# A change to a kernel

A Trainium2 kernel in raw Bass. Each change is traced through the code before it is run; then its result is given, and at the end why.

## The inputs

From the reference program:

~~~python
D_MODEL = 1024
BATCH = 1
SEQ = 512
DEPTH = 2
DEC_BATCH = 8
DEC_SEQ = 8
PAST_LEN = 2048
PAGE_SIZE = 128
N_MIXERS = 2
N_ATTN_LAYERS = (DEPTH + N_MIXERS - 1) // N_MIXERS
N_REC_LAYERS = DEPTH // N_MIXERS
N_HEADS = 16
QK_NOPE = 64
QK_ROPE = 32
V_HEAD = 64
Q_LORA = 512
KV_LORA = 256
ROPE_THETA = 10000.0
SOFTMAX_SCALE = (QK_NOPE + QK_ROPE) ** -0.5
Q_BLOCK = 128
LRU_WIDTH = D_MODEL
N_LRU_BLOCKS = 8
LRU_BLOCK = LRU_WIDTH // N_LRU_BLOCKS
LRU_C = 8.0
REC_CONV_W = 4
D_FF = 3 * D_MODEL
FFN_CONV_W = 3
EPS = 1e-6
kernel_name = "hybrid_mla_rglru_convffn_step"
~~~

The reference program's inputs, by name, type and shape:

~~~text
x_prompt: float32 [1, 512, 1024]
x_sample: float32 [8, 8, 1024]
cache_ckv: float32 [1, 160, 128, 256]
cache_krope: float32 [1, 160, 128, 32]
page_table: int32 [8, 16]
state_lru_h: float32 [1, 8, 1024]
state_lru_conv: float32 [1, 8, 3, 1024]
state_ffn_conv: float32 [2, 8, 2, 3072]
norm_mix: float32 [2, 1024]
norm_ffn: float32 [2, 1024]
attn_w_down: float32 [1, 1024, 800]
attn_g_q_lora: float32 [1, 512]
attn_w_uq: float32 [1, 512, 1536]
attn_g_kv_lora: float32 [1, 256]
attn_g_qn: float32 [1, 64]
attn_g_qr: float32 [1, 32]
attn_g_kn: float32 [1, 64]
attn_g_kr: float32 [1, 32]
attn_w_uk: float32 [1, 256, 16, 64]
attn_w_uv: float32 [1, 256, 16, 64]
attn_w_o: float32 [1, 1024, 1024]
rec_w_in: float32 [1, 1024, 2048]
rec_conv_w: float32 [1, 4, 1024]
rec_conv_b: float32 [1, 1024]
rec_w_a: float32 [1, 8, 128, 128]
rec_b_a: float32 [1, 8, 128]
rec_w_i: float32 [1, 8, 128, 128]
rec_b_i: float32 [1, 8, 128]
rec_lambda: float32 [1, 1024]
rec_w_out: float32 [1, 1024, 1024]
ffn_w_up: float32 [2, 1024, 6144]
ffn_conv_w: float32 [2, 3, 3072]
ffn_conv_b: float32 [2, 3072]
ffn_w_down: float32 [2, 3072, 1024]
~~~

## The kernel

This version passes the check below. Parts that the changes do not touch are left out, as marked.

~~~python
from contextlib import ExitStack
import concourse.bass as bass
from concourse import mybir
F32 = mybir.dt.float32
F32R = mybir.dt.float32r
I32 = mybir.dt.int32
BF16 = mybir.dt.bfloat16
ALU = mybir.AluOpType
ACT = mybir.ActivationFunctionType
AX = mybir.AxisListType
P = 128
D = 1024
DC = D // P
TP, NB, TS = 512, 8, 8
TN = NB * TS
T = TP + TN
HT = T // 2
NH, DN, DR, DV = 16, 64, 32, 64
QL, KL = 512, 256
HQ = NH * TS
PAGES, PAGE = 16, 128
SEQ_BLOCKS = PAGES + 1
# ... lines 23 to 50 left out
A_UK, A_CKV, A_OT, A_V, A_QC, A_P = 0, 5120, 8576, 13184, XN, AP_
# ... lines 52 to 56 left out
def build(nc, I, O):
    with ExitStack() as ctx:
        def sb(name, shape, dt=F32):
            return ctx.enter_context(nc.sbuf_tensor(name, shape, dt))
        def sem(name):
            return ctx.enter_context(nc.semaphore(name))
# ... lines 63 to 73 left out
        snew = sb("snew", [P, NB, HQ])
# ... lines 75 to 79 left out
        ps = ctx.enter_context(nc.psum_tensor("ps", [P, 8, 512], F32))
        def area(off, *dims, dt=F32):
            n = 1
            for d in dims:
                n *= d
            if dt is F32:
                v = arena[:, off:off + n]
            else:
                v = nc.alloc_sbuf_tensor_at(f"split_{off}_{n}", [P, n], dt, offset=arena_at + 4 * off)[:]
            if len(dims) == 2:
                return v.rearrange("p (a b) -> p a b", a=dims[0])
            if len(dims) == 3:
                return v.rearrange("p (a b c) -> p a b c", a=dims[0], b=dims[1])
            if len(dims) == 4:
                return v.rearrange("p (a b c d) -> p a b c d", a=dims[0], b=dims[1], c=dims[2])
            return v
# ... lines 96 to 121 left out
        def load_tile(sp, t, src, it=0):
# ... lines 123 to 127 left out
        def split_hi(act, t, it=0):
# ... lines 129 to 131 left out
            act.copy(whi[:, t % RING, :], raw[:, t % RING, :]).then_inc(w_hi, 1)
        def split_lo(pool, t, it=0):
# ... lines 134 to 136 left out
        def product(pe, out, wh, wl, xh, xl, first, last):
            for o, a, b in zip(out, xh, xl):
                pe.matmul(o, wh, a, start=first, stop=False)
# ... lines 140 to 147 left out
        def tile_product(pe, t, a, xh, xl, it=0, at=0, kn=8, ready=None, part=None):
# ... lines 149 to 159 left out
        def ones_product(pe, bank, m, src, first=True, last=True, n=P):
            for i in range(2):
                mm = pe.matmul(ps[0:n, bank + i, 0:HT], m, src[:, i * HT:(i + 1) * HT], start=first, stop=last)
# ... lines 163 to 210 left out
        def add_x(dve, t, d, it=0):
# ... lines 212 to 214 left out
        def x_added(eng, t, it=0):
            eng.wait_ge(acc_free[t % 2], (t + AOFF) // 2 + 1 + 2 * it)
        s_id, s_cst, s_nat, s_small = sem("s_id"), sem("s_cst"), sem("s_nat"), sem("s_small")
        s_x = [sem(f"s_x{i}") for i in range(5)]
# ... lines 219 to 226 left out
        def load_x(sp, i):
            if i < 4:
                sp.dma_start(xin[:, i, :], I["x_prompt"][0, i * P:(i + 1) * P, :]).then_inc(s_x[i], 16)
            else:
                sp.dma_start(xin[0:TN, 4, :], I["x_sample"].rearrange("b t d -> (b t) d")).then_inc(s_x[4], 16)
# ... lines 232 to 256 left out
        def transpose_inputs(pe):
# ... lines 258 to 263 left out
            for i in range(XTOK):
                n = P if i < 4 else TN
                pe.wait_ge(s_x[i], 16)
# ... lines 267 to 281 left out
        def input_squares(act):
            for i in range(XTOK):
                n = P if i < 4 else TN
                act.wait_ge(s_x[i], 16)
# ... lines 286 to 372 left out
        def down_high(act, c):
            act.wait_ge(d_f, c + 1)
            act.copy(cq_hi[:, c, :] if c < 4 else ckv_hi[:, c - 4, :], down_dst(c)).then_inc(d_hi, 1)
# ... lines 376 to 443 left out
        def rows_kept(act, a, g):
            act.wait_ge(on_ps, g + 1)
            b = 2 * (a % 2)
            act.copy(onat[:, 2 * g:2 * g + 2, :], ps[:, b:b + 2, 0:KL + DR]).then_inc(acc_free[a % 2], 1)
# ... lines 448 to 456 left out
        qc = area(A_QC, NH, T)
# ... lines 458 to 467 left out
        def load_uq(sp, t):
            sp.wait_ge(w_used, t - RING + 1)
            w = I["attn_w_uq"][0].rearrange("(k p) (h e) -> p k h e", p=P, e=DN + DR)
            for j in range(2):
                c = UQ_CHUNK[UQ_TILE.index(t) + j]
                for k in range(4):
                    dst = raw[:, t % 4, (4 * j + k) * P:(4 * j + k + 1) * P]
# ... lines 475 to 478 left out
                    sp.dma_start(dst.rearrange("p (h e) -> p h e", e=e), src).then_inc(w_loaded[t % 4], 16)
# ... lines 480 to 485 left out
        def uk_high(act, k):
            t = UK0 + k
            act.wait_ge(w_loaded[t % RING], loaded(t))
            act.copy(uk[:, 0, k, 0:768], raw[:, t % RING, 0:768])
            act.copy(uk[:, 0, k, 896:1152], raw[:, t % RING, 768:1024]).then_inc(w_hi, 1)
# ... lines 491 to 504 left out
        def uk_turned(act, k, a):
# ... lines 506 to 509 left out
            act.copy(wukT[:, :, k * P:(k + 1) * P], ps[:, b:b + 2, :].rearrange("p a (j n) -> p (a j) n", n=P))\
# ... lines 511 to 638 left out
        qs = area(A_P + 2048, NH, TN)
# ... lines 640 to 642 left out
        vals = area(A_V, 4, D)
# ... lines 644 to 699 left out
        def value_kept(eng, copy, i, s):
            eng.wait_ge(v_ps, i + 1)
            copy(vals[:, i // 2, (i % 2) * 512:(i % 2 + 1) * 512], ps[:, V_BANK[i], :]).then_inc(s, 1)
        def head_turn(v, j):
            k, odd = j // 2, j % 2
            return v[:, k, :, :].rearrange("p b (h o t) -> p b h o t", o=2, t=TS)[:, :, :, odd, :]
        def values_dve(dve):
# ... lines 707 to 709 left out
            dve.tensor_copy(snew[DN:DN + DR, :, :].rearrange("p b (h t) -> p b h t", h=NH),
# ... lines 711 to 735 left out
        def values_act(act):
# ... lines 737 to 739 left out
            value_kept(act, act.copy, 0, v_act)
            value_kept(act, act.copy, 1, v_act)
            uq_done(act, 11)
            key_root(act, 0)
            value_kept(act, act.copy, 4, v_act)
            value_kept(act, act.copy, 5, v_act)
            for j in range(4):
                act.wait_ge(qa_ps, j + 1)
                for b in range(NB):
                    ins = act.copy(head_turn(qabs[0], j)[:, b],
# ... lines 750 to 761 left out
        UNITS = 4 * NH
# ... lines 763 to 829 left out
        def prompt_pe(pe):
# ... lines 831 to 849 left out
            attend(pe, NH - 1)
        def prompt_act(act):
            for u in range(UNITS + LAG):
# ... lines 853 to 864 left out
                if u >= LAG:
# ... lines 866 to 868 left out
                    if qb == 0 and h >= 2:
                        act.wait_ge(p_o, h - 1)
                    act.copy(pT[:, h % 2, 0:qb + 1, qb * P:(qb + 1) * P],
                             ps[:, 2 + v % 2, 0:(qb + 1) * P].rearrange("p (k q) -> p k q", q=P)).then_inc(p_tev, 1)
        def prompt_dve(dve):
            for u in range(UNITS + 1):
                if u < UNITS:
                    h, qb = divmod(u, 4)
                    n = (qb + 1) * P
                    dve.wait_ge(p_s, u + 1)
                    if u >= 4:
                        dve.wait_ge(p_exp, u - 3)
                    dve.tensor_reduce(cols[:, u % 4:u % 4 + 1], ps[:, u % 2, 0:n], AX.X, ALU.max, negate=True)\
                       .then_inc(p_max, 1)
                if u >= 1:
                    v = u - 1
                    m = (v % 4 + 1) * P
                    dve.wait_ge(p_exp, v + 1)
                    dve.reciprocal(cols[:, 8 + v % 4:9 + v % 4], cols[:, 4 + v % 4:5 + v % 4]).then_inc(p_inv, 1)
                    dve.wait_ge(p_inv, v + 1)
                    dve.tensor_scalar(pr[v % 4][:, 0:m], pr[v % 4][:, 0:m], cols[:, 8 + v % 4:9 + v % 4], None,
                                      ALU.mult).then_inc(p_ok, 1)
                if u < UNITS:
                    if u % 8 == 1 and h // 2 < 7:
                        key_evacuate(dve, h // 2 + 1)
                    if u % 8 == 6 and h // 2 < 7:
                        key_norm(dve, h // 2 + 1)
                    if u % 8 == 7 and u >= 15:
                        outputs(dve, u // 8 - 1)
                    if u in (32, UNITS - 1):
                        new_block(dve, 0 if u == 32 else 1)
                    if u == 32:
                        dve.memset(cpg[:, 0:PAGES, KL:KL + 1], 1.0).then_inc(s_init, 1)
            outputs(dve, 7)
        def outputs(dve, j):
            dve.wait_ge(p_o, 2 * j + 2)
            if j == 0:
                dve.wait_ge(s_onat, 64)
            dve.tensor_copy(oT[:, j, 0:TP], ps[:, 6, :]).then_inc(p_oev, 1)
        def new_block(dve, g):
            dve.wait_ge(p_n, 8 * g + 8)
            for b in range(NB):
                ins = dve.tensor_tensor(snew[0:TN, b, g * 64:(g + 1) * 64].rearrange("p (h t) -> p h t", h=8),
                                        ps[0:TN, 7, :].rearrange("p (h b t) -> p b h t", h=8, b=NB)[:, b],
                                        nmask[:, b * TS:(b + 1) * TS].unsqueeze(1).to_broadcast([TN, 8, TS]), ALU.add)
            ins.then_inc(p_nev, 1)
        cpg = area(A_QC, 2 * PAGES, 260)
        s_all = [area(A_P + i * SEQ_BLOCKS * HQ, SEQ_BLOCKS, HQ) for i in range(2)]
        a_sb = [area(A_P + 2 * SEQ_BLOCKS * HQ + i * 512, 4, HQ) for i in range(2)]
        sqk = area(A_P + 2 * SEQ_BLOCKS * HQ + 1024, 2, 1024)
        ctxT = area(A_CKV, 2, NH, TN)
        ct_hi = area(A_CKV + 2048, 5, P, dt=F32R)
        ct_lo = area(A_CKV + 2048 + 5 * P, 5, P, dt=F32R)
        krp = sb("krp", [P, 8, DR])
        krT = sb("krT", [3 * DR, 2, P], F32R)
        qr_s = sb("qr_s", [3 * DR, 2, HQ], F32R)
        ssq = sb("ssq", [P, 2, 4 * NH])
        cx = area(A_V, KL)
# ... lines 927 to 938 stand in the diff
        g_ln, g_rs, g_s1, g_s = sem("g_ln"), sem("g_rs"), sem("g_s1"), sem("g_s")
        q_hi, q_lo = sem("q_hi"), sem("q_lo")
        x_max, x_mt, x_m, x_dg, x_mb, x_sub, x_exp, x_ctx, x_inv, x_cx, x_ct, x_cev = (
            sem("x_max"), sem("x_mt"), sem("x_m"), sem("x_dg"), sem("x_mb"), sem("x_sub"), sem("x_exp"),
            sem("x_ctx"), sem("x_inv"), sem("x_cx"), sem("x_ct"), sem("x_cev"))
        s_init = sem("s_init")
        def first(b):
            return isinstance(b, int) and b == 0
        def page_load(sp, b, par, i, free):
            page = sp.value_load(pt[0:1, bass.ds(b * PAGES + i, 1)], min_val=0, max_val=I["cache_ckv"].shape[1] - 1)
            src = I["cache_ckv"][0][bass.ds(page, 1), :, :].rearrange("a p c -> p (a c)")
            if free and i in (0, 2):
                sp.wait_ge(t_ps, b * PAGES + i // 2 - 3)
            elif (free and i >= 4) or i >= 8 or (par and not free):
                sp.wait_ge(t_ps, b * PAGES + i - 6)
            sp.dma_start(cpg[:, par * PAGES + i, 0:KL], src).then_inc(pg_in[i % 8], 16)
            src = I["cache_krope"][0][bass.ds(page, 1), :, :].rearrange("a p c -> p (a c)")
            sp.dma_start(krp[:, i % 8, :], src).then_inc(pg_in[i % 8], 16)
        def turn(pe, b, par, i):
            for j in range(1 if i % 4 else 4):
                pe.wait_ge(pg_in[(i + j) % 8], 32 * (b * 2 + i // 8 + 1))
            if i >= 2 or not first(b):
                pe.wait_ge(t_lo, b * PAGES + i - 1)
            bank = 3 + i % 2
            for k in range(2):
                mm = pe.transpose(ps[:, bank, k * P:(k + 1) * P], cpg[:, par * PAGES + i, k * P:(k + 1) * P], ident)
            if i % 4 == 0:
                mm = pe.transpose(ps[:, bank, 2 * P:3 * P],
                                  krp[:, i % 8:i % 8 + 4, :].rearrange("p a b -> p (a b)"), ident)
            mm.then_inc(t_ps, 1)
        def ct(v, i):
            at = 3 * (i % 2)
            return v[:, at:at + (3 if i % 4 == 0 else 2), :]
        def ct_all(v, i):
            return ct(v, i).rearrange("p a b -> p (a b)")
        def rope_rows(v, i):
            return f32(v[DR * (i % 4):DR * (i % 4 + 1), 2, :])
        def page_products(pe, b, par, i):
            pe.wait_ge(t_lo, b * PAGES + i + 1)
            later = i >= 1 or not first(b)
            if i == 0:
                pe.wait_ge(q_hi, b + 1)
                pe.wait_ge(q_lo, b + 1)
            c0 = [0, 384, 768 if par else 896]
            for j in range(3):
                if later:
                    pe.wait_ge(kb_sq, 3 * (b * PAGES + i) - 2 + j)
                    if j == 2:
                        pe.wait_ge(a_ev, b * PAGES + i)
                col = slice(c0[j], c0[j] + 384)
                for k in range(2):
                    pe.matmul(ps[:, j, 0:384], ct(ct_hi, i)[:, k, :], uk[:, 0, k, col], start=(k == 0), stop=False)
                    pe.matmul(ps[:, j, 0:384], ct(ct_hi, i)[:, k, :], uk[:, 1, k, col], start=False, stop=False)
                    mm = pe.matmul(ps[:, j, 0:384], ct(ct_lo, i)[:, k, :], uk[:, 0, k, col], start=False,
                                   stop=(k == 1))
                mm.then_inc(kb_mm, 1)
# ... lines 995 to 1002 stand in the diff
            if i == 3:
                pe.wait_ge(x_max, b + 1)
                pe.wait_ge(x_cev, b + 1)
                pe.transpose(ps[:, 7, 0:P], mx, ident).then_inc(x_mt, 1)
            if i == 5:
                pe.wait_ge(x_dg, b + 1)
# ... lines 1009 to 1015 stand in the diff
                    rhs = cpg[:, par * PAGES + k, 0:KL + 1] if k < PAGES else cnat[:, :]
                    mm = pe.matmul(ps[:, 7, 0:KL + 1], s_all[par][0:n, k, :], rhs, start=(k == 0),
                                   stop=(k == SEQ_BLOCKS - 1))
                if i == 13:
                    mm.then_inc(x_ctx, 1)
            if i == 15:
                pe.wait_ge(x_cx, b + 1)
                for k in range(2):
                    mm = pe.transpose(ps[:, 7, k * P:(k + 1) * P], cx[:, k * P:(k + 1) * P], ident)
                mm.then_inc(x_ct, 1)
        def seq_pe(pe, b, par, tail, last):
            for i in range(PAGES):
                if i < PAGES - 1:
                    turn(pe, b, par, i + 1)
                elif not last:
                    turn(pe, b + 1, 1 - par, 0)
                page_products(pe, b, par, i)
                if tail:
                    tail_pe(pe, b - 1, 1 - par, i)
        def hi_act(act, b, par, i):
            act.wait_ge(t_ps, b * PAGES + i + 1)
            if i >= 2 or not first(b):
# ... lines 1038 to 1051 stand in the diff
            act.activation(v, v, ACT.Ln, bias=EPS, scale=1.0 / DN).then_inc(g_ln, 1)
            act.wait_ge(g_ln, b * 4 + g + 1)
            act.activation(v, v, ACT.Exp, scale=-0.5).then_inc(g_rs, 1)
        def query_act(act, b, par, first):
            if not first:
                act.wait_ge(b_mm, PAGES * (b - 1))
            rope = snew[DN:DN + DR, bass.ds(b, 1), :].rearrange("p a q -> p (a q)")
            act.copy(qr_s[0:DR, par, :], rope)
            act.copy(qr_s[2 * DR:3 * DR, par, :], rope)
            c0 = 768 if par else 1152
            act.copy(uk[:, 0, :, c0:c0 + P], f32(qabs[0][:, :, bass.ds(b, 1), :]).rearrange("p k a q -> p k (a q)"))\
               .then_inc(q_hi, 1)
        def query_dve(dve, b, par, first):
            if not first:
                dve.wait_ge(kb_mm, 3 * PAGES * (b - 1))
                dve.wait_ge(b_mm, PAGES * (b - 1))
                dve.wait_ge(x_ctx, b - 1)
            c0 = 768 if par else 1152
            dve.tensor_copy(uk[:, 1, :, c0:c0 + P], f32(qabs[1][:, :, bass.ds(b, 1), :]).rearrange("p k a q -> p k (a q)"))
            dve.wait_ge(q_hi, b + 1)
            dve.tensor_tensor(qr_s[DR:2 * DR, par, :], snew[DN:DN + DR, bass.ds(b, 1), :].rearrange("p a q -> p (a q)"),
                              f32(qr_s[2 * DR:3 * DR, par, :]), ALU.subtract)
            dve.tensor_copy(s_all[par][0:TN, PAGES, :], snew[0:TN, bass.ds(b, 1), :].rearrange("p a q -> p (a q)"))\
# ... lines 1075 to 1080 stand in the diff
                    hi_act(act, b, par, i + 1)
                elif not last:
                    hi_act(act, b + 1, 1 - par, 0)
                for j in range(3):
                    act.wait_ge(kb_mm, 3 * (b * PAGES + i) + j + 1)
                    if j == 0 and (i >= 2 or not first(b)):
                        act.wait_ge(sq_ok, b * PAGES + i - 1)
                    if j < 2:
                        dst, src = sqk[:, i % 2, j * 384:(j + 1) * 384], ps[:, j, 0:384]
# ... lines 1090 to 1099 stand in the diff
            act.activation(v, v, ACT.Exp).then_inc(x_exp, 1)
        def lo_dve(dve, b, par, i):
            dve.wait_ge(t_hi, b * PAGES + i + 1)
            if i >= 2 or not first(b):
# ... lines 1104 to 1121 stand in the diff
            dve.tensor_tensor(flat, flat, ps[:, 5 + g % 2, :], ALU.add).then_inc(g_s, 1)
            dve.wait_ge(g_s, n + 1)
            if g == 0:
                if not (isinstance(b, int) and b == 0):
                    dve.wait_ge(x_max, b)
                dve.tensor_tensor(run, flat[:, 0:2 * P], flat[:, 2 * P:4 * P], ALU.max).then_inc(x_run, 1)
            else:
                for k in range(2):
                    dve.wait_ge(x_run, b * 8 + 2 * g - 1 + k)
                    dve.tensor_tensor(run, run, flat[:, 2 * k * P:2 * (k + 1) * P], ALU.max).then_inc(x_run, 1)
        def tail_dve(dve, b, par, i):
            if i == 2:
                dve.wait_ge(x_run, 8 * b + 7)
                dve.tensor_tensor(mx, run[:, 0:P], run[:, P:2 * P], ALU.max).then_inc(x_run, 1)
                dve.wait_ge(x_run, 8 * b + 8)
                dve.wait_ge(q_lo, b + 1)
                dve.tensor_tensor(mx, mx, s_all[par][:, PAGES, :], ALU.max).then_inc(x_max, 1)
            if i == 4:
                dve.wait_ge(x_mt, b + 1)
                dve.tensor_reduce(cols[:, 12:13], ps[:, 7, 0:P], AX.X, ALU.max).then_inc(x_m, 1)
                dve.wait_ge(x_m, b + 1)
# ... lines 1143 to 1151 stand in the diff
                dve.reciprocal(cols[:, 13:14], ps[:, 7, KL:KL + 1]).then_inc(x_inv, 1)
                dve.wait_ge(x_inv, b + 1)
                dve.tensor_scalar(cx, ps[:, 7, 0:KL], cols[:, 13:14], None, ALU.mult).then_inc(x_cx, 1)
            if i == 15:
                dve.wait_ge(x_ct, b + 1)
                for k in range(2):
                    ins = dve.tensor_copy(ctxT[:, k, :, bass.ds(b * TS, TS)],
                                          ps[:, 7, k * P:(k + 1) * P].rearrange("p (h t) -> p h t", t=TS))
                ins.then_inc(x_cev, 1)
        def seq_dve(dve, b, par, tail, last):
            for i in range(PAGES):
                if i < PAGES - 1:
                    lo_dve(dve, b, par, i + 1)
# ... lines 1165 to 1173 stand in the diff
                if i % 4 == 1 and (i > 1 or not first(b)):
                    if i == 1:
                        group_dve(dve, b - 1, 1 - par, 3)
                    else:
                        group_dve(dve, b, par, i // 4 - 1)
                if tail:
                    tail_dve(dve, b - 1, 1 - par, i)
                if i == 14 and not last:
                    query_dve(dve, b + 1, 1 - par, isinstance(b, int) and b == 0)
        LAST = NB - 1
        def sample_pe(pe):
            turn(pe, 0, 0, 0)
            pe.wait_ge(p_oev, 8)
            pe.wait_ge(p_nev, 2)
            pe.wait_ge(s_init, 2)
            seq_pe(pe, 0, 0, False, False)
            for r in range(3):
                seq_pe(pe, r * 2 + 1, 1, True, False)
                seq_pe(pe, r * 2 + 2, 0, True, False)
            seq_pe(pe, LAST, 1, True, True)
            for i in range(PAGES):
                tail_pe(pe, LAST, 1, i)
            pe.wait_ge(s_uv, 16)
            pe.wait_ge(x_cev, NB + 1)
            for h in range(NH):
                r = slice(DV * (h % 2), DV * (h % 2) + DV)
                for k in range(2):
                    mm = pe.matmul(ps[r, 0, (h // 2) * TN:(h // 2 + 1) * TN], uv2[:, k, h * DV:(h + 1) * DV],
                                   ctxT[:, k, h, :], start=(k == 0), stop=(k == 1))
            mm.then_inc(o_mm, 1)
        uv2 = area(A_UK, 2, D)
        o_hi, o_lo = h_hi, h_lo
        o_mm, o_ev = sem("o_mm"), sem("o_ev")
        def sample_act(act):
            hi_act(act, 0, 0, 0)
            act.wait_ge(qa_lo, 4)
            query_act(act, 0, 0, True)
            seq_act(act, 0, 0, False, False)
            with act.Fori(0, 3) as r:
                seq_act(act, r * 2 + 1, 1, True, False)
# ... lines 1214 to 1219 stand in the diff
                split_hi(act, WO0 + d)
            act.wait_ge(x_cev, NB + 1)
            for c in range(DC):
                if c == 0:
                    act.wait_ge(o_ev, 1)
                act.copy(o_hi[:, c, :], oT[:, c, :]).then_inc(d_hi, 1)
        def sample_dve(dve):
            dve.wait_ge(p_tev, UNITS)
            dve.wait_ge(p_o, NH)
            lo_dve(dve, 0, 0, 0)
            dve.memset(s_all[0][TN:P, PAGES, :], NEG).then_inc(x_cev, 1)
            dve.memset(s_all[1][TN:P, PAGES, :], NEG)
            dve.memset(cpg[:, PAGES:2 * PAGES, KL:KL + 1], 1.0).then_inc(s_init, 1)
            query_dve(dve, 0, 0, True)
            seq_dve(dve, 0, 0, False, False)
            with dve.Fori(0, 3) as r:
                seq_dve(dve, r * 2 + 1, 1, True, False)
                seq_dve(dve, r * 2 + 2, 0, True, False)
            seq_dve(dve, LAST, 1, True, True)
            group_dve(dve, LAST, 1, 3)
            for i in range(PAGES):
                tail_dve(dve, LAST, 1, i)
            dve.wait_ge(o_mm, 1)
            dve.tensor_copy(oT[:, :, TP:T], ps[:, 0, :].rearrange("p (c t) -> p c t", c=DC)).then_inc(o_ev, 1)
            for c in range(DC):
                dve.wait_ge(d_hi, c + 7)
                if c >= DC - 2:
                    dve.wait_ge(d_lo, c + 1)
                dve.tensor_tensor(o_lo[:, c, :], oT[:, c, :], f32(o_hi[:, c, :]), ALU.subtract).then_inc(d_lo, 1)
        def sample_sp(sp):
            sp.wait_ge(s_small, 16 * SMALL_DMAS)
            sp.wait_ge(p_n, 8)
            for b in range(2):
                if b:
                    sp.wait_ge(s_init, 2)
                for i in range(PAGES):
                    page_load(sp, b, b % 2, i, False)
            with sp.Fori(0, 3) as r:
                for par in range(2):
                    for i in range(PAGES):
                        page_load(sp, r * 2 + 2 + par, par, i, True)
            sp.wait_ge(kb_mm, 3 * PAGES * NB)
            sp.dma_start(uv2, I["attn_w_uv"][0].rearrange("(k p) h d -> p k (h d)", p=P)).then_inc(s_uv, 16)
        def proj_src(name):
            w = I[name][0].rearrange("(k p) n -> p k n", p=P)
            return lambda d: w[:, :, d * P:(d + 1) * P]
        def proj_act(act, t0, i, split):
            for d in range(DC):
                if t0 + d + LEAD > split:
                    split_hi(act, t0 + d + LEAD)
                x_added(act, t0 + d)
                norm_chunk_act(act, i, d)
        def proj_dve(dve, t0, i):
            for d in range(DC):
                add_x(dve, t0 + d, d)
                x_added(dve, t0 + d)
                norm_chunk_dve(dve, i, d)
        def proj_pool(pool, t0, i):
# ... lines 1278 to 1299 left out
        gb = area(R1, 2, GB + NB * (FW - 1 + TS))
        CBN = GB + NB * (FW - 1 + TS) - (FW - 1)
# ... lines 1302 to 1304 left out
        SG = FW - 1 + TS
        S = {k: sem(f"f_{k}") for k in ("nat", "par", "parev", "conv", "silu", "h", "ch", "tail", "tailev", "store")}
        def gate_out(dve, pr_, buf, pad, w):
            dve.tensor_tensor(buf[:, pad:pad + HT], ps[:, 2 * pr_, 0:HT], rs[0][:, 0:HT], ALU.mult)
            dve.tensor_tensor(buf[:, pad + HT:pad + TP], ps[:, 2 * pr_ + 1, 0:TP - HT], rs[0][:, HT:TP], ALU.mult)
            dst = buf[:, TP + pad:TP + pad + NB * w].rearrange("p (b t) -> p b t", t=w)[:, :, pad:pad + TS]
            return dve.tensor_tensor(dst, ps[:, 2 * pr_ + 1, TP - HT:HT].rearrange("p (b t) -> p b t", t=TS),
                                     rs[0][:, TP:T].rearrange("p (b t) -> p b t", t=TS), ALU.mult)
# ... lines 1313 to 1327 left out
        def ffn_pe(pe, l, t0, i):
            def up(s, r, first):
                for j in range(2):
                    t = t0 + 2 * j
                    it = s * 6 + r
                    tile_product(pe, t, t + AOFF, xn_hi, xn_lo, it,
                                 ready=norm_ready(pe, i) if first and j == 0 else None).then_inc(w_used, 1)
                    if first and j == 0:
# ... lines 1336 to 1364 left out
        def ffn_act(act, l, t0, i, nxt):
            def up(s, r, first):
                for j in range(2):
# ... lines 1368 to 1370 left out
                    if first and j == 0:
# ... lines 1372 to 1408 left out
        def ffn_dve(dve, l, t0, nxt):
# ... lines 1410 to 1415 left out
            def up(s, r):
                for j in range(2):
# ... lines 1418 to 1429 left out
                    dve.tensor_copy(last[:, FW - 1:FT].rearrange("p (w b) -> p b w", b=NB),
                                    gb[:, j, GB:GB + NB * SG].rearrange("p (b t) -> p b t", t=SG)[:, :, TS:SG])
# ... lines 1432 to 1444 left out
                    dve.tensor_tensor(hf[:, j, TP:T].rearrange("p (b t) -> p b t", t=TS),
                                      cb_new(j), ps[:, 2 * q + 1, TP - HT:HT].rearrange("p (b t) -> p b t", t=TS),
# ... lines 1447 to 1470 left out
        def cb_new(j):
            return cb[:, j, GB:GB + NB * SG].rearrange("p (b t) -> p b t", t=SG)[:, :, 0:TS]
        def tails_pe(pe, second):
# ... lines 1474 to 1477 left out
            for c in range(16, FC) if second else range(16):
                mm = pe.transpose(ps[0:2 * FT, 4 + c % 16 // 4, c % 4 * P:(c % 4 + 1) * P], ftail[:, c, :], ident)
                if c % 4 == 3:
                    mm.then_inc(S["tail"], 1)
        def tails_act(act, second):
            for c in range(4, FC // 4) if second else range(4):
                act.wait_ge(S["tail"], c + 1)
                act.copy(frow[0:2 * FT, c * 512:(c + 1) * 512], ps[0:2 * FT, 4 + c % 4, :]).then_inc(S["tailev"], 1)
# ... lines 1486 to 1495 left out
        XS = XP + TS
# ... lines 1497 to 1547 left out
        def prompt_new(v, off):
            return v[:, 0:TP], v[:, XW:XB].rearrange("p (b t) -> p b t", t=XS)[:, :, off:off + TS]
# ... lines 1550 to 1601 left out
        def rec_high(act, n):
            act.wait_ge(r_y, n + 1)
            act.copy(h_hi[:, n, :], yh).then_inc(r_yh, 1)
# ... lines 1605 to 1607 left out
        def rec_act(act):
            act.wait_ge(s_gw, 32)
            for g in range(2):
                act.copy(gw[:, g, 0, :, :].rearrange("p a b -> p (a b)"), gw_raw[:, g, :]).then_inc(res_h, 1)
            for n in range(DC + 1):
                if n < 2:
                    split_hi(act, xr_t(n) + LEAD)
                if n < DC:
# ... lines 1616 to 1618 left out
                    src, dst = prompt_new(xcv[:, n % 2, :], 0), xch[:, n % 2, :]
                    act.copy(dst[:, 0:TP], src[0])
                    act.copy(dst[:, TP:T].rearrange("p (b t) -> p b t", t=TS), src[1]).then_inc(r_hi, 1)
# ... lines 1622 to 1630 left out
        def rec_finish_dve(dve, n, ch):
            dve.wait_ge(r_ti, n + 1)
            xp_, xs_ = prompt_new(xcv[:, n % 2, :], 0)
            new = lambda v: v[:, TP:T].rearrange("p (b t) -> p b t", t=TS)
# ... lines 1635 to 1644 left out
            h0 = rpar[:, n, R_H:R_H + NB].unsqueeze(2)
            ch(dve.tensor_tensor(cols[:, 16:24].unsqueeze(2), a0, h0, ALU.mult))
            ch(dve.tensor_tensor(b0, b0, cols[:, 16:24].unsqueeze(2), ALU.add))
# ... lines 1648 to 1650 left out
            dve.tensor_copy(hl[:, n, 1:1 + NB].unsqueeze(2), new(mm_)[:, :, TS - 1:TS])
            dve.wait_ge(r_ge, n + 1)
            dve.tensor_tensor(yh, mm_, gl[:, n % 2, :], ALU.mult).then_inc(r_y, 1)
        def rec_dve(dve, ch):
            dve.memset(xrb[:, :, 0:XP], 0.0)
            for n in range(DC):
                t = xr_t(n)
                buf, out = xrb[:, n % 2, :], xcv[:, n % 2, 0:XC]
                if n == 0:
                    dve.wait_ge(n_rs, 3)
                ch(dve.tensor_copy(buf[:, XW:XB].rearrange("p (b t) -> p b t", t=XS)[:, :, 0:XP],
                                   rpar[:, n, R_CS:R_CS + NB * XP].rearrange("p (b w) -> p b w", b=NB)))
                dve.wait_ge(w_used, t + 1)
                gate_out(dve, t % 2, buf, XP, XS).then_inc(acc_free[t % 2], 1)
                dve.wait_ge(acc_free[t % 2], (t + AOFF) // 2 + 1)
                dve.tensor_copy(hl[:, n, 1 + NB:1 + NB + XP], buf[:, TP:XW])
                dve.tensor_copy(hl[:, n, 1 + NB + XP:HL].rearrange("p (w b) -> p b w", b=NB),
                                buf[:, XW:XB].rearrange("p (b t) -> p b t", t=XS)[:, :, TS:XS])
                ch(dve.tensor_scalar(out, buf[:, 0:XC], rpar[:, n, R_CW:R_CW + 1], rpar[:, n, R_CB:R_CB + 1],
                                     ALU.mult, ALU.add))
                for k in range(1, RW):
                    ins = dve.scalar_tensor_tensor(out=out, in0=buf[:, k:k + XC],
                                                   scalar=rpar[:, n, R_CW + k:R_CW + k + 1], in1=out,
                                                   op0=ALU.mult, op1=ALU.add)
                    if k < RW - 1:
                        ch(ins)
                ins.then_inc(r_conv, 1)
                dve.wait_ge(r_hi, n + 1)
                src, hi, lo = prompt_new(xcv[:, n % 2, :], 0), f32(xch[:, n % 2, :]), xcl[:, n % 2, :]
                dve.tensor_tensor(lo[:, 0:TP], src[0], hi[:, 0:TP], ALU.subtract)
                new = lambda v: v[:, TP:T].rearrange("p (b t) -> p b t", t=TS)
                dve.tensor_tensor(new(lo), src[1], new(hi), ALU.subtract).then_inc(r_lo, 1)
                if n >= 2:
                    rec_low(dve, n - 2)
                if n:
                    rec_finish_dve(dve, n - 1, ch)
            rec_low(dve, DC - 2)
            rec_finish_dve(dve, DC - 1, ch)
            rec_low(dve, DC - 1)
        def gw_pool(pool):
            for g in range(2):
                pool.wait_ge(res_h, g + 1)
                pool.tensor_tensor(gw[:, g, 1, :, :].rearrange("p a b -> p (a b)"), gw_raw[:, g, :],
                                   f32(gw[:, g, 0, :, :]).rearrange("p a b -> p (a b)"), ALU.subtract)\
                    .then_inc(res_l, 1)
        def states_pe(pe):
            for c in range(DC):
                mm = pe.transpose(ps[0:HL, 4 + c // 4, (c % 4) * P:(c % 4 + 1) * P], hl[:, c, :], ident)
            mm.then_inc(rp_ps, 1)
        def states_dve(dve):
            dve.wait_ge(rp_ps, 2)
            dve.tensor_copy(hn[0:HL, :].rearrange("p (a b) -> p a b", a=2), ps[0:HL, 4:6, :]).then_inc(rp_ev, 1)
        def rec_store(sp):
            sp.wait_ge(rp_ev, 2)
            sp.dma_start(O["lru_h_prompt"][0], hn[0:1, :]).then_inc(s_onat, 16)
            sp.dma_start(O["lru_h_sample"][0], hn[1:1 + NB, :]).then_inc(s_onat, 16)
            sp.dma_start(O["lru_conv_prompt"][0, 0], hn[1 + NB:1 + NB + XP, :]).then_inc(s_onat, 16)
            for w in range(XP):
# ... lines 1709 to 1715 stand in the diff
            pe.wait_ge(acc_free[1 - last % 2], (last - 1) // 2 + 1)
            for i in range(5):
                n = P if i < 4 else TN
                b = 2 * (i % 2)
                if i >= 2:
                    pe.wait_ge(xt_ev, XTOK + i - 1)
                for c in range(DC):
                    mm = pe.transpose(ps[0:n, b + c // 4, (c % 4) * P:(c % 4 + 1) * P], xT[:, c, i * P:i * P + n], ident)
                mm.then_inc(xt_ps, 1)
        def out_dve(dve):
            for i in range(5):
                n = P if i < 4 else TN
# ... lines 1728 to 1734 stand in the diff
            for i in range(5):
# ... lines 1736 to 1742 stand in the diff
            load_x(sp, 0)
            load_x(sp, 1)
            load_tile(sp, 0, down_src(0))
            for i in range(2, XTOK):
                load_x(sp, i)
            load_tile(sp, 1, down_src(1))
            sp.dma_start(cst[:, 2 * P:], I["consts"][:, 2 * P:]).then_inc(s_cst, 16)
            load_tile(sp, 2, down_src(2))
            load_tile(sp, 3, down_src(3))
            load_gains(sp)
            for t in range(4, UQ0):
                load_tile(sp, t, down_src(t))
            for t in range(UQ0, UK0):
                load_uq(sp, t)
            for k in range(2):
                load_latent(sp, UK0 + k, "attn_w_uk", k)
            load_uq(sp, UQ_TILE[11])
            for k in range(2):
                load_latent(sp, UV0 + k, "attn_w_uv", k)
            wo = proj_src("attn_w_o")
            for d in range(4):
                load_tile(sp, WO0 + d, wo(d))
            down_store(sp)
            sample_sp(sp)
            for d in range(4, DC):
                load_tile(sp, WO0 + d, wo(d))
            sp.wait_ge(x_ctx, NB)
            ffn_load(sp, 0, FFN0)
            rec_load(sp)
            out = proj_src("rec_w_out")
            for d in range(DC):
                load_tile(sp, OUT0 + d, out(d))
                if d == 3:
                    rec_store(sp)
            sp.wait_ge(s_onat, 160)
            ffn_load(sp, 1, FFN1)
# ... lines 1779 to 1786 stand in the diff
                split_lo(pool, t)
            for k in range(2):
# ... lines 1789 to 1794 stand in the diff
            ffn_pool(pool, FFN0, 2)
            gw_pool(pool)
            for t in range(REC0 + LEAD, OUT0 + LEAD):
                split_lo(pool, t)
            proj_pool(pool, OUT0, 3)
            ffn_pool(pool, FFN1, None)
        @block.scalar
        def _(act):
            act.preload_act_table_set("natural_log_exp_and_others")
            load_rows(act)
            input_squares(act)
            split_hi(act, 0)
            act.wait_ge(rp_ev, 1)
            act.wait_ge(xt_ev, XTOK)
            for c in range(DC):
                norm_high(act, 0, c)
                if c == 4:
                    split_hi(act, 1)
            input_root(act)
            down_act(act)
            decay_act(act)
            uq_act(act)
            values_act(act)
            prompt_act(act)
            sample_act(act)
            proj_act(act, WO0, 1, WO0 + LEAD - 1)
            ffn_act(act, 0, FFN0, 1, 2)
            rec_act(act)
            proj_act(act, OUT0, 3, OUT0 + LEAD)
            ffn_act(act, 1, FFN1, 3, None)
        @block.vector
        def _(dve):
            ch = Chain(dve, d_ch)
            keep_inputs(dve)
            down_dve(dve)
            uq_dve(dve)
            values_dve(dve)
            prompt_dve(dve)
            sample_dve(dve)
            proj_dve(dve, WO0, 1)
            decay_dve(dve, ch)
            ffn_dve(dve, 0, FFN0, 2)
            rec_dve(dve, ch)
            states_dve(dve)
            proj_dve(dve, OUT0, 3)
            ffn_dve(dve, 1, FFN1, None)
            out_dve(dve)
        @block.tensor
        def _(pe):
            transpose_inputs(pe)
            down_pe(pe)
            uq_pe(pe)
            values_pe(pe)
            prompt_pe(pe)
            sample_pe(pe)
            attention_out_pe(pe)
            ffn_pe(pe, 0, FFN0, 1)
            rec_pe(pe)
            rec_out_pe(pe)
# ... lines 1854 to 1860 left out
_OUTS = [("y_prompt", (1, TP, D)), ("y_sample", (NB, TS, D)), ("ckv_prompt", (1, 1, TP, KL)),
         ("krope_prompt", (1, 1, TP, DR)), ("ckv_sample", (1, NB, TS, KL)), ("krope_sample", (1, NB, TS, DR)),
# ... lines 1863 to 1865 left out
def constants():
# ... lines 1867 to 1873 left out
    same = i[:, None] // DR == i[None, :] // DR
# ... lines 1875 to 1879 left out
    ok = (j[:, None] // TS == j[None, :] // TS) & (j[:, None] <= j[None, :])
    c[:TN, C_NM:C_NM + TN] = np.where(ok, 0.0, NEG)
    pos = np.concatenate([np.arange(TP), PAGES * PAGE + np.arange(TN) % TS]).astype(np.float32)
# ... lines 1883 to 1893 left out
    arrays, I, O = {}, {}, {}
# ... lines 1895 to 1897 left out
        I[name] = nc.dram_tensor(f"in_{name}", a.shape, _mybir.dt.from_np(a.dtype), kind="ExternalInput").ap()
# ... lines 1899 to 1903 left out
~~~

## The check

Each version is built for the chip and then run in the instruction-level simulator with its race detector on. The run must end, and the outputs must be finite and agree with the reference within bounds. A version can fail by a data race, a semaphore race, a deadlock, NaN or inf, wrong values, a read of memory that it has not written, or a refusal by the build. The simulator fills memory that was never written with NaN and refuses most reads of bytes that still belong to an earlier tile. The race detector takes semaphore waits and drains, with what follows from them, as order. Queue order serves between TensorE's matmuls and transposes, except in the row-tile case below; on another engine it does not order a compute instruction's write after an earlier compute instruction's read, whatever the distance. It also counts as data races, when nothing orders them, two engines on one PSUM bank and 32-partition quadrant, reads included; two matmuls from different row tiles of one tiling mode into one bank and quadrant; and two Pool instructions in which different Q7 cores both read or both write the same 16 partitions, the cores being counted from each operand's start partition. A wait on an engine's compute instruction covers its earlier compute instructions. Most reads of SBUF or PSUM bytes last written under another tensor's name are refused, padding included.

## Change 1, to the kernel above

~~~diff
--- before.py
+++ after.py
@@ -927,12 +927,13 @@
         mx = area(A_V + 256, P)
         dg = area(A_V + 384, P)
         run = area(A_V + 512, 2 * P)
+        mb = area(A_V + 768, P)
         x_run = sem("x_run")
         PARTS = [range(0, 5), range(5, 9), range(9, 13), range(13, SEQ_BLOCKS)]
         def part(v, c):
             return v[:, PARTS[c][0]:PARTS[c][-1] + 1, :]
         pg_in = [sem(f"pg_in{i}") for i in range(8)]
-        kr_hi, kr_lo = sem("kr_hi"), sem("kr_lo")
+        kr_in, x_mbs = sem("kr_in"), sem("x_mbs")
         t_ps, t_hi, t_lo, kb_mm, kb_sq, a_ev, b_mm, sq_ok = (
             sem("t_ps"), sem("t_hi"), sem("t_lo"), sem("kb_mm"), sem("kb_sq"), sem("a_ev"), sem("b_mm"),
             sem("sq_ok"))
@@ -995,8 +996,7 @@
             g = i // 4
             if i % 4 == 0 and (g >= 2 or not first(b)):
                 pe.wait_ge(g_s, b * 4 + g - 1)
-            pe.wait_ge(kr_hi, b * PAGES + i + 1)
-            pe.wait_ge(kr_lo, b * PAGES + i + 1)
+            pe.wait_ge(kr_in, b * PAGES + i + 1)
             pe.matmul(ps[:, 5 + g % 2, (i % 4) * HQ:(i % 4 + 1) * HQ], krT[:, i % 2, :], qr_s[:, par, :],
                       start=True, stop=True).then_inc(b_mm, 1)
         def tail_pe(pe, b, par, i):
@@ -1009,7 +1009,7 @@
                 pe.matmul(ps[:, 7, P:2 * P], ones, dg, start=True, stop=True).then_inc(x_mb, 1)
             if 10 <= i <= 13:
                 if i == 10:
-                    pe.wait_ge(x_sub, 4 * b + 4)
+                    pe.wait_ge(x_mbs, b + 1)
                 pe.wait_ge(x_exp, 4 * b + i - 9)
                 for k in PARTS[i - 10]:
                     n = P if k < PAGES else TN
@@ -1038,14 +1038,8 @@
                 act.wait_ge(kb_mm, 3 * (b * PAGES + i - 1))
             n = 3 * P if i % 4 == 0 else KL
             if i % 4 == 0 and (i or not first(b)):
-                act.wait_ge(kr_hi, b * PAGES + i)
+                act.wait_ge(kr_in, b * PAGES + i)
             act.copy(ct_all(ct_hi, i), ps[:, 3 + i % 2, 0:n]).then_inc(t_hi, 1)
-            if i >= 2 or not first(b):
-                act.wait_ge(b_mm, b * PAGES + i - 1)
-            if i % 4 == 0:
-                act.wait_ge(t_hi, b * PAGES + i + 1)
-            act.copy(krT[0:DR, i % 2, :], rope_rows(ct_hi, i))
-            act.copy(krT[DR:2 * DR, i % 2, :], rope_rows(ct_hi, i)).then_inc(kr_hi, 1)
         def group_act(act, b, g):
             act.wait_ge(sq_ok, b * PAGES + 4 * g + 4)
             v = ssq[:, g % 2, :]
@@ -1075,6 +1069,8 @@
                .then_inc(q_lo, 1)
         def seq_act(act, b, par, tail, last):
             for i in range(PAGES):
+                if tail and i == 6:
+                    max_kept(act, b - 1)
                 if i == 8 and not last:
                     query_act(act, b + 1, 1 - par, isinstance(b, int) and b == 0)
                 if i < PAGES - 1:
@@ -1090,10 +1086,19 @@
                     else:
                         dst, src = sqk[:, i % 2, 768:1024], ps[:, 2, P * par:P * par + 256]
                     act.activation(dst, src, ACT.Square).then_inc(kb_sq, 1)
+                g, q0 = i // 4, 0 if par else 256
+                if i % 4 == 0 and (i >= 8 or not first(b)):
+                    act.wait_ge(g_s1, b * 4 + g - 1)
+                act.copy(a_sb[g % 2][:, i % 4, :], ps[:, 2, q0:q0 + HQ]).then_inc(a_ev, 1)
                 if i % 4 == 0 and (i or not first(b)):
                     group_act(act, b if i else b - 1, i // 4 - 1 if i else 3)
                 if tail and 7 <= i <= 10:
                     part_exp(act, b - 1, 1 - par, i - 7)
+        def max_kept(act, b):
+            act.wait_ge(x_mb, b + 1)
+            if not first(b):
+                act.wait_ge(x_sub, 4 * b)
+            act.copy(mb, ps[:, 7, P:2 * P]).then_inc(x_mbs, 1)
         def part_exp(act, b, par, c):
             act.wait_ge(x_sub, 4 * b + c + 1)
             v = part(s_all[par], c).rearrange("p a b -> p (a b)")
@@ -1104,18 +1109,40 @@
                 dve.wait_ge(b_mm, b * PAGES + i - 1)
             n = 3 * P if i % 4 == 0 else KL
             if i % 4 == 0 and (i or not first(b)):
-                dve.wait_ge(kr_lo, b * PAGES + i)
+                dve.wait_ge(kr_in, b * PAGES + i)
             dve.tensor_tensor(ct_all(ct_lo, i), ps[:, 3 + i % 2, 0:n], f32(ct_all(ct_hi, i)), ALU.subtract).then_inc(t_lo, 1)
-            if i % 4 == 0:
-                dve.wait_ge(t_lo, b * PAGES + i + 1)
-            dve.tensor_copy(krT[2 * DR:3 * DR, i % 2, :], rope_rows(ct_lo, i)).then_inc(kr_lo, 1)
+        def rope_pool(pool, b, i):
+            n = b * PAGES + i
+            pool.wait_ge(t_lo, n - i % 4 + 1)
+            if n >= 2:
+                pool.wait_ge(b_mm, n - 1)
+            if n:
+                pool.wait_ge(kr_in, n)
+            if n % 4 == 3 and n > 4:
+                pool.wait_ge(g_s1, n // 4)
+            pool.tensor_copy(krT[0:DR, i % 2, :], rope_rows(ct_hi, i))
+            pool.tensor_copy(krT[DR:2 * DR, i % 2, :], rope_rows(ct_hi, i))
+            pool.tensor_copy(krT[2 * DR:3 * DR, i % 2, :], rope_rows(ct_lo, i)).then_inc(kr_in, 1)
+        def group_pool(pool, b, g):
+            n = b * 4 + g
+            pool.wait_ge(kr_in, min(4 * n + 7, PAGES * NB))
+            pool.wait_ge(g_rs, n + 1)
+            pool.wait_ge(a_ev, 4 * n + 4)
+            if b >= 2:
+                pool.wait_ge(x_ctx, b - 1)
+            dst = s_all[b % 2][:, 4 * g:4 * g + 4, :].rearrange("p a (h t) -> p (a h) t", t=TS)
+            pool.tensor_tensor(dst, a_sb[g % 2].rearrange("p a (h t) -> p (a h) t", t=TS),
+                               ssq[:, g % 2, :].unsqueeze(2).to_broadcast([P, 4 * NH, TS]), ALU.mult).then_inc(g_s1, 1)
+        def sample_pool(pool):
+            rope_pool(pool, 0, 0)
+            for n in range(PAGES * NB):
+                if n + 1 < PAGES * NB:
+                    rope_pool(pool, (n + 1) // PAGES, (n + 1) % PAGES)
+                if n % 4 == 1 and n > 1:
+                    group_pool(pool, (n // 4 - 1) // 4, (n // 4 - 1) % 4)
+            group_pool(pool, LAST, 3)
         def group_dve(dve, b, par, g):
             n = b * 4 + g
-            dve.wait_ge(g_rs, n + 1)
-            dve.wait_ge(a_ev, b * PAGES + 4 * g + 4)
-            dst = s_all[par][:, 4 * g:4 * g + 4, :].rearrange("p a (h t) -> p (a h) t", t=TS)
-            dve.tensor_tensor(dst, a_sb[g % 2].rearrange("p a (h t) -> p (a h) t", t=TS),
-                              ssq[:, g % 2, :].unsqueeze(2).to_broadcast([P, 4 * NH, TS]), ALU.mult).then_inc(g_s1, 1)
             dve.wait_ge(g_s1, n + 1)
             dve.wait_ge(b_mm, b * PAGES + 4 * g + 4)
             flat = s_all[par][:, 4 * g:4 * g + 4, :].rearrange("p a q -> p (a q)")
@@ -1143,9 +1170,9 @@
                 dve.tensor_scalar(dg, ident, cols[:, 12:13], None, ALU.mult).then_inc(x_dg, 1)
             if 6 <= i <= 9:
                 if i == 6:
-                    dve.wait_ge(x_mb, b + 1)
+                    dve.wait_ge(x_mbs, b + 1)
                 v = part(s_all[par], i - 6)
-                dve.tensor_tensor(v, v, ps[:, 7, P:2 * P].unsqueeze(1).to_broadcast([P, len(PARTS[i - 6]), HQ]),
+                dve.tensor_tensor(v, v, mb.unsqueeze(1).to_broadcast([P, len(PARTS[i - 6]), HQ]),
                                   ALU.subtract).then_inc(x_sub, 1)
             if i == 14:
                 dve.wait_ge(x_ctx, b + 1)
@@ -1165,9 +1192,7 @@
                 elif not last:
                     lo_dve(dve, b + 1, 1 - par, 0)
                 n = b * PAGES + i
-                q0 = 0 if par else 256
                 dve.wait_ge(kb_sq, 3 * n + 3)
-                dve.tensor_copy(a_sb[(i // 4) % 2][:, i % 4, :], ps[:, 2, q0:q0 + HQ]).then_inc(a_ev, 1)
                 dve.tensor_reduce(ssq[:, (i // 4) % 2, (i % 4) * NH:(i % 4 + 1) * NH],
                                   sqk[:, i % 2, :].rearrange("p (h e) -> p h e", e=DN), AX.X, ALU.add)\
                    .then_inc(sq_ok, 1)
@@ -1214,6 +1239,7 @@
                 seq_act(act, r * 2 + 2, 0, True, False)
             seq_act(act, LAST, 1, True, True)
             group_act(act, LAST, 3)
+            max_kept(act, LAST)
             for c in range(4):
                 part_exp(act, LAST, 1, c)
             for d in range(LEAD):
@@ -1709,7 +1735,6 @@
                 row = 1 + NB + XP + w * NB
                 sp.dma_start(O["lru_conv_sample"][0, :, w, :], hn[row:row + NB, :]).then_inc(s_onat, 16)
         yn = area(R1, 2, D)
-        s_y = [sem("s_y0"), sem("s_y1")]
         def out_pe(pe):
             last = TILES - 1 + AOFF
             pe.wait_ge(acc_free[last % 2], last // 2 + 1)
@@ -1728,7 +1753,7 @@
                 b = 2 * (i % 2)
                 dve.wait_ge(xt_ps, XTOK + i + 1)
                 if i >= 2:
-                    dve.wait_ge(s_y[i % 2], 16 * (i // 2))
+                    dve.wait_ge(s_x[i % 2], 16 + 16 * (i // 2))
                 dve.tensor_copy(yn[0:n, i % 2, :].rearrange("p (a b) -> p a b", a=2), ps[0:n, b:b + 2, :])\
                    .then_inc(xt_ev, 1)
         def out_store(sp):
@@ -1736,7 +1761,7 @@
                 n = P if i < 4 else TN
                 sp.wait_ge(xt_ev, XTOK + i + 1)
                 dst = O["y_prompt"][0, i * P:(i + 1) * P, :] if i < 4 else O["y_sample"].rearrange("b t d -> (b t) d")
-                sp.dma_start(dst, yn[0:n, i % 2, :]).then_inc(s_y[i % 2], 16)
+                sp.dma_start(dst, yn[0:n, i % 2, :]).then_inc(s_x[i % 2], 16)
         @block.sync
         def _(sp):
             sp.dma_start(cst[:, 0:2 * P], I["consts"][:, 0:2 * P]).then_inc(s_id, 16)
@@ -1779,8 +1804,8 @@
             ffn_store(sp)
             out_store(sp)
             sp.wait_ge(S["store"], 96)
-            sp.wait_ge(s_y[0], 48)
-            sp.wait_ge(s_y[1], 32)
+            sp.wait_ge(s_x[0], 64)
+            sp.wait_ge(s_x[1], 48)
         @block.gpsimd
         def _(pool):
             for t in range(UK0):
@@ -1789,6 +1814,7 @@
                 uk_low(pool, k)
             for t in range(UQ_TILE[11], WO0):
                 split_lo(pool, t)
+            sample_pool(pool)
             for d in range(LEAD):
                 split_lo(pool, WO0 + d)
             proj_pool(pool, WO0, 1)
~~~

### Trace

1. The diff, hunk by hunk.
- New area `mb` at `A_V + 768`, 128 fp32.
- `kr_hi`, `kr_lo` are replaced by `kr_in`, `x_mbs`.
- `page_products` waits on `kr_in` before the rope matmul (`krT`, banks 5/6).
- `tail_pe` at i = 10 waits on `x_mbs` instead of `x_sub`, for bank 7.
- `hi_act` loses its `krT` copies and its `b_mm` and `t_hi` waits.
- `seq_act` calls `max_kept` at i = 6 and takes over the bank 2 to `a_sb` copy (`a_ev`, `g_s1`).
- `lo_dve` loses its `krT` copy. New `rope_pool`, `group_pool` and `sample_pool` put those copies and the `s_all` scaling on Pool.
- `group_dve` loses the multiply and its `g_rs` and `a_ev` waits.
- `tail_dve` subtracts `mb` instead of bank 7.
- `seq_dve` loses the `a_sb` copy.
- `sample_act` adds `max_kept(act, LAST)`.
- The output stores count on `s_x[0]`, `s_x[1]` instead of `s_y`.
- The Pool block calls `sample_pool`.

2. Legality on Pool. All Pool operands (`krT`, `ct_hi`, `ct_lo`, `s_all`, `a_sb`, `ssq`) are SBUF, so the PSUM ban on GpSimd is respected. `krT` is F32R written from an `f32` view. Whether a Pool copy may write F32R, or shift between quadrants, the Trainium skill does not say. A refusal cannot be derived from the printed lines.

3. Partitions of `rope_pool`. DR = 32. `rope_rows(v, i)` is `v[DR * (i % 4):DR * (i % 4 + 1), 2, :]`, a 32-partition operand starting at 0, 32, 64 or 96. The three outputs start at 0, 32 and 64 of `krT`. Counted from each operand's start, every operand uses core 0 for its first 16 partitions and core 1 for its next 16.
- Copies 1 and 2 both read `rope_rows(ct_hi, i)`, same start, same cores.
- Writes to `krT[0:32]`, `[32:64]`, `[64:96]` keep their starts for every i and for both slots.
- `ct_hi` block 2 and `ct_lo` block 2 are read at start 32·(i%4); a given partition is always reached from the same start.

4. Do accesses to different buffers on the same 16 partitions by different cores meet unordered? The rule concerns two Pool instructions in which different cores both read, or both write, the same 16 partitions.
- Within one `rope_pool`, reads share one start and writes lie on disjoint partitions.
- Between `rope_pool` n−1 and n, `pool.wait_ge(kr_in, n)` covers all earlier copies.
- Rope against group: a group reads partitions 32–47 with core 2, while a rope copy with i%4 = 1 reads them with core 0 and writes `krT[32:48]` with core 0. An order is therefore needed both ways.

5. Pool order by hand: rope 0, 1, 2, 3, 4, 5, 6, group 0, rope 7, 8, 9, 10, group 1, rope 11, and so on.
- Group 0 comes at loop n = 5, after rope 6. It waits `kr_in >= 7`, which is rope 6 complete.
- Rope 7 has n%4 = 3 and n > 4, so it waits `g_s1 >= 1`, which is group 0 complete.
- Group 1 waits `kr_in >= 11` (rope 10). Rope 11 waits `g_s1 >= 2`.
- Group 30 comes at loop n = 125 after rope 126 and waits 127. Rope 127 waits `g_s1 >= 31`.
- Group 31 waits min(131, 128) = 128.

Both directions are ordered on every trip.

6. Neighbours at the ends of `sample_pool`. Before rope 0 stand the `split_lo` instructions up to tile WO0−1, 128 partitions wide. Rope 0 writes `krT[32:64]` with cores 0–1 where `split_lo` writes with cores 2–3. Rope 0 waits `t_lo >= 1`, which follows `turn(pe, 0, 0, 0)`. PE reaches that turn after `values_pe`, which consumes the split tiles. The wait that consumes the low halves is in left-out lines. After group 31, `split_lo(pool, WO0)` follows a 128-partition instruction with aligned cores, and the last rope is covered by `kr_in >= 128`.

7. `ct_hi` and `ct_lo` block 2. It is written for i%4 = 0 only. Rope n waits `t_lo >= n − i%4 + 1`, and `lo_dve` waited `t_hi` first, so both halves are present. Rewriting at page n waits `kr_in >= n` on ACT and on DVE, which covers ropes n−4 to n−1. `krT` slot reuse: `b_mm >= n − 1` is the matmul of page n−2, the same slot. The `b_mm` wait removed from ACT guarded only `krT`.

8. Bank 2. ACT squares it and then copies it; DVE no longer touches it. PE rewrites after `kb_sq` and `a_ev >= b*PAGES + i`, which is the copy of page n−1. For `a_sb[g % 2]` at global group N, ACT waits `g_s1 >= N − 1`, meaning group N−2 is done. It is skipped only for N = 0 and 1.

9. `ssq`. Pool reads slot N%2 after `g_rs >= N+1`. DVE rewrites that slot at page 4(N+2). In DVE order `group_dve` N runs at page 4N+5 and waits `g_s1 >= N+1`, which precedes page 4N+8.

10. `s_all[par]`. The Pool write for sequence b waits `x_ctx >= b − 1`, the context matmul of b−2. That matmul followed `x_exp` and `x_sub` for all four parts. The `run` maxima of b−2 precede through `x_max`. For b = 0 and 1 the earlier users of `A_P` precede through `t_lo`, which follows `p_tev` and `p_o` on DVE.

11. `mb` and bank 7. `run` spans `A_V` + 512 to 767, so `mb` at 768–895 overlaps nothing. It is an fp32 arena slice, written by `max_kept` before DVE's read at `x_mbs >= b+1`.
- ACT's bank read follows `x_mb`, which follows `x_dg`, so DVE's reduce at i = 4 is finished.
- PE's write at i = 10 waits `x_mbs >= b+1`. DVE's next bank 7 read waits `x_ctx`.
- The rewrite of `mb` waits `x_sub >= 4b`, all four subtractions of b−1.
- In the loop `b − 1` = 2r gives a threshold of 0 at r = 0, met at once.
- Earlier `vals` readers on PE precede `x_mb`.

12. Cycles.
- ACT at i = 6 waits `x_mb` from PE's i = 5 tail. PE needs turn 6 (`t_lo` of page 4), `kb_sq` of page 4, and `x_dg` from DVE's i = 4. ACT supplied its part of these by its i = 5.
- Group 0 needs `g_rs` from ACT at i = 4 and rope 6 (`b_mm >= 5`).
- DVE at i = 5 waits `g_s1 >= 1`. Its `lo_dve` 6 is already issued, and `lo_dve` 8 (`kr_in >= 8`) comes at i = 7.
- ACT's `hi_act` 8 at i = 7 needs rope 7, which needs `b_mm >= 6`, available after page 5.
- Group at b = 2, g = 0 needs `x_ctx >= 1`, given during sequence 1.
- Final tail: `max_kept(LAST)` follows `group_act`; `x_mb = 8` depends on DVE and Pool group 31 only.

No wait points forward in these trips.

13. `s_x` reuse. Each starts at 16 after `load_x`. Store 0 brings `s_x[0]` to 32, and DVE i = 2 waits 32. Store 2 waits `xt_ev` of that copy, so it cannot fill the count early. i = 3 waits 32 on `s_x[1]`, i = 4 waits 48. The finals are 16+48 = 64 and 16+32 = 48, as waited. The early waits at 16 on PE and ACT precede the stores through the data chain.

14. Weighing. No fault follows from the printed lines. The riskiest new access is Pool's quadrant-shifted `krT` copy beside the 128-partition `group_pool` multiply, closed by `pool.wait_ge(kr_in, min(4 * n + 7, PAGES * NB))` and `pool.wait_ge(g_s1, n // 4)`. Residual risk lies in a refusal of those Pool copies and in the unprinted order before rope 0. The forecast is a pass.

Verdict before the run: it passes the check (chance of passing: 70 in 100).

### Result

The version passed the check. It also gave the right result on a Trainium2 chip.

## Why change 1 passed

A near version failed with a data race:

~~~text
RaceCondition: Serialization hazard (Pool instruction with Q7 core 6 reading SBUF partitions 96-111 then Pool instruction with Q7 core 0 reading SBUF partitions 96-111): the earlier instruction is Pool instruction #46 and engine Pool is only synchronized with Pool instructions through #45 when the current instruction issues; two Q7 cores both reading, or both writing, the same 16 SBUF partitions at the same time can corrupt data and hang the Pool engine (seen on trn2 hardware). Make the Pool engine wait for the earlier instruction's completion before it issues the current one.
Earlier instruction:
[cut]
~~~

From that version to this one:

~~~diff
--- before.py
+++ after.py
@@ -1119,6 +1119,6 @@
             if n:
                 pool.wait_ge(kr_in, n)
-            if n % 4 == 2 and n > 4:
-                pool.wait_ge(g_s1, n // 4 - 1)
+            if n % 4 == 3 and n > 4:
+                pool.wait_ge(g_s1, n // 4)
             pool.tensor_copy(krT[0:DR, i % 2, :], rope_rows(ct_hi, i))
             pool.tensor_copy(krT[DR:2 * DR, i % 2, :], rope_rows(ct_hi, i))
~~~

The weakest place is the Pool queue in `sample_pool`, where two partition layouts alternate. The rule is in the check and the message: two Pool instructions in which different Q7 cores both read, or both write, the same 16 partitions must be ordered, cores counted from each operand's start. The `group_pool` multiply spans 128 partitions, so core 6 reads 96-111. A `rope_pool` copy with `i % 4 == 3` reads `rope_rows` from partition 96, so core 0 reads them.

Pool issues ropes 0 to 6, group 0, rope 7. That is 7 × 3 = 21 copies before group 0, and rope 7 reads from partition 96. `pool.wait_ge(g_s1, n // 4)` at `n % 4 == 3` makes rope 7 wait for `g_s1 >= 1`, group 0 complete. The near version waited at `n % 4 == 2` on `n // 4 - 1`: rope 6 waits for 0, rope 7 for no group, and `kr_in >= 7` covers only ropes 0 to 6. The pair is likely group 0 then rope 7. On trn2 this has been seen to corrupt data and hang the engine, as the message says; the near version was not run on a chip.

The other direction is closed by `pool.wait_ge(kr_in, min(4 * n + 7, PAGES * NB))`. The Trainium skill's GPSIMD Engine Reference says consecutive Pool instructions do not order the cores.

The trace in hindsight. Steps 4 and 5 decided it: step 4 saw that rope copies and the group multiply reach the same partitions from different cores, and step 5 recounted both waits (`kr_in` 7, 11, 127, 128; `g_s1` 1, 2, 31). One clause is false: step 11 says that `mb` overlaps nothing, but it lies inside `vals = area(A_V, 4, D)`; that step's last bullet covers this overlap. Step 4 illustrated with partitions 32–47; the copy that follows a group reads from 96, the partitions in the message.

Step 2 left the F32R, quadrant-shifting Pool copies open; the build accepted them and the chip run gave the right result. Step 6 rested on left-out lines for the order before rope 0, and step 11 on them for the `vals` readers; the race detector reported neither.

To carry over. When work moves to Pool and instructions with different start partitions share its queue, write out the issue order and check that each one waits on the completion of the neighbour whose cores cover the same 16 partitions, in both directions and even across different buffers. Recount which trip directly follows the wide instruction, since a wait one trip early with a count one lower orders nothing there.
